# A change to a kernel

A Trainium2 kernel in raw Bass. Each change is traced through the code before it is run; then its result is given, and at the end why.

## The inputs

From the reference program:

~~~python
D_MODEL = 1024
BATCH = 1
SEQ = 512
DEPTH = 2
HEAD_DIM = 64
GROUP_HEADS = 4
GROUP_WIDTH = GROUP_HEADS * HEAD_DIM
N_MIXERS = 4
MIX_WIDTH = N_MIXERS * GROUP_WIDTH
DIFF_HALF = HEAD_DIM // 2
MLSTM_CHUNK = 64
MLSTM_CONV = 4
HGRN_KEY = 64
HGRN_CHUNK = 16
NSA_KV_DIM = HEAD_DIM
CMP_LEN = 32
CMP_STRIDE = 16
SEL_BLOCK = 64
SEL_TOPK = 16
WINDOW = 512
Q_BLOCK = 128
N_GROUPS = 4
EXPERTS_PER_GROUP = 8
TOPK_IN_GROUP = 2
D_EXPERT = 256
EPS = 1e-6
NEG_INF = -1e30
LB_FLOOR = 1e-30
F32 = jnp.float32
IN_WIDTHS = (
    GROUP_WIDTH, GROUP_WIDTH, GROUP_WIDTH,
    GROUP_WIDTH, GROUP_WIDTH, GROUP_WIDTH, GROUP_HEADS, GROUP_HEADS, GROUP_WIDTH,
    GROUP_HEADS * HGRN_KEY, GROUP_HEADS * HGRN_KEY, GROUP_WIDTH, GROUP_WIDTH,
    GROUP_WIDTH, 6 * NSA_KV_DIM, 3 * GROUP_HEADS,
)
IN_COLS = sum(IN_WIDTHS)
kernel_name = "hymba_style_diffattn_mlstm_hgrn2_nsa_hmoe"
~~~

The reference program's inputs, by name, type and shape:

~~~text
x: float32 [1, 512, 1024]
norm_mix: float32 [2, 1024]
norm_ffn: float32 [2, 1024]
w_in: float32 [2, 1024, 3476]
w_out: float32 [2, 1024, 1024]
diff_q_gain: float32 [2, 32]
diff_k_gain: float32 [2, 32]
diff_lambda: float32 [2, 4, 32]
diff_sub_gain: float32 [2, 4, 64]
mlstm_conv: float32 [2, 4, 512]
mlstm_gate_bias: float32 [2, 2, 4]
mlstm_out_gain: float32 [2, 4, 64]
hgrn_lower_bounds: float32 [2, 256]
hgrn_out_gain: float32 [2, 4, 64]
nsa_cmp_pos: float32 [2, 2, 32, 64]
nsa_cmp_w1: float32 [2, 2, 2048, 64]
nsa_cmp_w2: float32 [2, 2, 64, 64]
nsa_q_gain: float32 [2, 64]
nsa_k_gain: float32 [2, 3, 64]
nsa_out_gain: float32 [2, 4, 64]
moe_w_group: float32 [2, 1024, 4]
moe_b_group: float32 [2, 4]
moe_w_expert: float32 [2, 1024, 32]
moe_b_expert: float32 [2, 32]
moe_w_gate: float32 [2, 4, 8, 1024, 256]
moe_w_up: float32 [2, 4, 8, 1024, 256]
moe_w_down: float32 [2, 4, 8, 256, 1024]
~~~

## The kernel

This version passes the check below. Parts that the changes do not touch are left out, as marked.

~~~python
import math
from contextlib import ExitStack
import numpy as np
import concourse.bass as bass
from concourse import mybir
F32 = mybir.dt.float32
I32 = mybir.dt.int32
ALU = mybir.AluOpType
ACT = mybir.ActivationFunctionType
AX = mybir.AxisListType
LAYERS, SEQ, DIM = 2, 512, 1024
P = 128
NC = SEQ // P
KD = DIM // P
# ... lines 15 to 21 left out
NCMP = (SEQ - CMP_LEN) // CMP_STRIDE + 1
EXPERTS, GROUPS, PER_GROUP, FF = 32, 4, 8, 256
HB = 32
NB = SEQ // HB
# ... lines 26 to 64 left out
UNITS = [(i, i + 1) for i in range(0, PAIRED, 2)] + [(i,) for i in range(PAIRED, len(ITERS))]
UNIT_OF = {i: n for n, u in enumerate(UNITS) for i in u}
QK_COPIES = [[(("h", 4 * j + i), ("mask", i)) for i in range(4)] for j in range(2)] + \
    [[(("q", 2), ("gain", 1))], [(("q", 3), ("gain", 1))], [(("q", 4), ("mask", 4))], [(("q", 5), ("mask", 4))],
     [(("q", 6), ("gain", 3))], [(("q", 7), ("gain", 4))]]
ST = 1760
SLOTS = 64
BLOCKS = 48
# ... lines 73 to 79 stand in the diff
    out = []
    for k in range(-1, len(UNITS) + 2):
        if k + 1 < PAIRED // 2:
            out += [("S", i) for i in UNITS[k + 1]]
        elif k + 1 < len(UNITS) and (k + 1 - PAIRED // 2) % 2 == 0:
            out += [("S", UNITS[k + 1][0]), ("S", UNITS[k + 2][0])]
        if 0 <= k - 1 < len(UNITS):
# ... lines 87 to 92 left out
def psum_plan():
# ... lines 94 to 102 left out
    for l in range(LAYERS):
        for k in range(KD):
            add("all", (l, "ht", k))
        for g, parts in enumerate(PROJ):
            for kind, _, _, what in parts:
                if kind == "t":
# ... lines 109 to 136 left out
        for k in range(KD):
# ... lines 138 to 140 left out
        for kind, i in attention_order():
            add("all", (l, kind, i))
        for k in YT_ORDER:
            add("all", (l, "yt", k))
        for c in range(NC):
            for j in range(2):
                add("all", (l, "wo", c, j))
        for k in range(KD):
            add("all", (l, "h2", k))
        add("all", (l, "rt"))
# ... lines 151 to 164 left out
def build(nc, d, out):
    ctx = ExitStack()
    with ctx:
        def sb(name, shape, dt=F32):
            return ctx.enter_context(nc.sbuf_tensor(name, shape, dt))
        def sem(name):
            return ctx.enter_context(nc.semaphore(name))
        X = sb("X", [P, NC, DIM])
# ... lines 173 to 179 stand in the diff
            v = M[:, a:a + n]
            if len(shape) == 2:
                v = v.rearrange("p (a b) -> p a b", a=shape[0])
            if len(shape) == 3:
# ... lines 184 to 190 stand in the diff
        QKT = area(25680, [8, SEQ])
        mraw = area(21584, [4, SEQ + 3])
        mqk = area(35920, [4, SEQ])
        hqf = area(33872, [4, SEQ])
        probs = [area(13392 + 4096 * j, [4, 512]) for j in range(2)]
        negSs = [area(13392 + 4096 * j + 2048, [4, 512]) for j in range(2)]
        probT = area(37968, [2, 512])
        kcT = area(29776, [2, SEQ])
# ... lines 199 to 202 left out
        gA, gM, gMt = (area(a, [SEQ])[0:HEADS, :] for a in (37968, 38480, 34896))
        Vm = area(21584, [NC, HEADS, HD + 1])
        WT = area(22624, [2, 1280])
        D = area(33872, [2, SEQ])
        E = area(34896, [2, SEQ])
        b = area(25680, [2, SEQ])
        kk = area(26704, [2, SEQ])
        Xe = area(27728, [2, SEQ])
        qt = area(28752, [2, SEQ])
        kt = area(29776, [2, SEQ])
        kn = area(30800, [2, NC, P])
        A = area(31824, [HEADS, SEQ])
        St = M[:, 0:2048].rearrange("p (a v i) -> p a v i", a=2, v=HD)
        U = M[:, 2048:4096].rearrange("p (a v i) -> p a v i", a=2, v=HD)
        decay = M[:, 25680:27728].rearrange("p (a v i) -> p a v i", a=2, v=HD)
# ... lines 218 to 225 stand in the diff
        si = area(12340, [TABW]).bitcast(I32)
        ebt = area(12392, [TABW])[0:1, :].bitcast(I32)
        actT = area(12700, [2, P])
        rt = area(12956, [NC, 36])
        wr = area(13100, [KD, 36])
        rtmp = area(37968, [16 * EXPERTS])
        hots = area(38480, [NC, 2 * EXPERTS])
# ... lines 233 to 246 left out
        yc = area(25680, [NC, 2 * DIM])
        ident = K[:, K_ID:K_ID + P]
        caus = K[:, K_CAUS:K_CAUS + P]
        index = sb("index", [P, 2, 2], I32)
# ... lines 251 to 272 left out
        nopcell, tmp = small(1), sb("scratch", [P, 2 * HD])
        rbest, rsecond, rmark, gprob, rx1 = (small(NC) for _ in range(5))
        ghot, rx0 = small(NC, GROUPS), small(NC, GROUPS)
        hot1, hot2, l8 = (small(NC, PER_GROUP) for _ in range(3))
        rx = (rx0, rx1)
        group_logits = small(NC, GROUPS, PER_GROUP)
        rank, blk, quot = (small(2 * NC) for _ in range(3))
        ebf = small(TABW)
        which = small(2 * NC)
# ... lines 282 to 288 stand in the diff
        s = {n: sem(n) for n in names}
        full = [sem(f"bank_full{i}") for i in range(8)]
        free = [sem(f"bank_free{i}") for i in range(8)]
        x_in = [sem(f"x_in{c}") for c in range(NC)]
        yc_in = [sem(f"yc_in{c}") for c in range(NC)]
        w_in_sem = [sem(f"w_in{i}") for i in range(2)]
        moe = [{n: sem(f"{n}_{l}") for n in """tr_full tr_copied gu_full silu_done act_ready turned_full actT_ready
            y_full y_copied gather0 gather1 scatter0 scatter1 gather_index scatter_index""".split()
# ... lines 297 to 302 stand in the diff
            if n:
                eng.wait_ge(free[b], n)
            return psum[b]
        def filled(ins, key):
            ins.then_inc(full[at[key][0]], 1)
        def ready(eng, key):
            b, n = at[key]
            eng.wait_ge(full[b], n + 1)
            return psum[b]
        def release(ins, key):
            ins.then_inc(free[at[key][0]], 1)
        def copied(eng, key):
            b, n = at[key]
            eng.wait_ge(free[b], n + 1)
        def x_ready(eng, l, c=NC - 1):
            if l:
                eng.wait_ge(s["x_new"], NC * (l - 1) + c + 1)
            else:
                eng.wait_ge(x_in[c], 16)
        def pairs(eng, l):
            eng.wait_ge(s["route_ready"], l + 1)
            return eng.value_load(ebt[0:1, BLOCKS:BLOCKS + 1], min_val=1, max_val=(BLOCKS - PEEL) // 2)
        def gathered(e, u):
            return 16 * (e // 2 + 1) if isinstance(e, int) else e * 8 + (16 - 8 * u)
        def slot(e, u):
            return e % RING if isinstance(e, int) else PEEL % RING + u
        def blocks(eng, more, step):
            for e in range(PEEL):
                step(e, e % 2, e // RING + 1)
            with eng.Fori(0, more) as turn:
                for u in range(2):
                    step(turn * 2 + (PEEL + u), u, turn + (PEEL // RING + 1))
# ... lines 335 to 337 left out
        def gain_column(gain):
            kind, i = gain
            return mgain[:, i:i + 1] if kind == "mask" else C[:, C_QK + i:C_QK + i + 1]
        def qk_tile(where):
            return (hT if where[0] == "h" else QKT)[:, where[1], :]
        TILES = [[(kind, a, n, what, c) for kind, a, n, what in parts for c in range(NC if kind == "n" else 1)]
                 for parts in PROJ]
        def ptile(l, g, kind, what, c):
            return (l, "pn", g, c) if kind == "n" else (l, "pt", what)
        def last_of(l, g):
            kind, _, _, what, c = TILES[g][-1]
            return ptile(l, g, kind, what, c)
        def projected(eng, l, groups):
            for g in groups:
                for kind, _, _, what, c in TILES[g][-4:]:
                    copied(eng, ptile(l, g, kind, what, c))
        block = ctx.enter_context(nc.Block())
        @block.sync
        def _(sp):
            for c in range(NC):
                sp.dma_start(X[:, c, :], d["x"][P * c:P * (c + 1), :]).then_inc(x_in[c], 16)
            sp.dma_start(K[:, :], d["constants"]).then_inc(s["const_in"], 16)
            def load_in(l, n):
                j = l * LOADS + n
                if n >= 2:
                    ready(sp, last_of(l, n - 2))
                if n < len(W_IN):
                    a, w = W_IN[n]
                    src = d["w_in"][l, :, a:a + w].rearrange("(k p) n -> p k n", p=P)
                else:
                    w = 512
                    a = 512 * (n - len(W_IN))
                    if n == LOADS - 1:
                        ready(sp, (l, "O", len(UNITS) - 1))
                    src = d["w_out"][l, :, a:a + w].rearrange("(k p) n -> p k n", p=P)
                sp.dma_start(wring[:, j % 2, :, 0:w], src).then_inc(w_in_sem[j % 2], 16)
            def gate_up(l, e, u, x, emptied):
                m = moe[l]
                if emptied is not None:
                    sp.wait_ge(m["gu_full"], emptied)
                i = slot(e, u)
                for j, name in enumerate(("moe_w_gate", "moe_w_up")):
                    sp.dma_start(wgu[i][:, j],
                                 d[name][l, x].rearrange("e (p k) f -> p (e k) f", p=P)).then_inc(m[f"gu_in{i}"], 16)
            def down(l, e, u, x, emptied):
                m = moe[l]
                if emptied is not None:
                    sp.wait_ge(m["y_full"], emptied)
                i = slot(e, u)
                sp.dma_start(wdn[i][:, :, :], d["moe_w_down"][l, x].rearrange("e (p k) f -> p (e k) f", p=P)) \
                    .then_inc(m[f"dn_in{i}"], 16)
# ... lines 389 to 404 stand in the diff
                    gate_up(l, e, e % 2, fixed(e), e - RING + 1)
                    if e > RING:
                        down(l, e - 1, (e - 1) % 2, fixed(e - 1), e - RING)
                down(l, PEEL - 1, 1, fixed(PEEL - 1), PEEL - RING)
                more = pairs(sp, l)
                with sp.Fori(0, more) as turn:
                    for u in range(2):
                        e = turn * 2 + (PEEL + u)
                        x = bass.ds(sp.value_load(ebt[0:1, bass.ds(e, 1)], min_val=0, max_val=EXPERTS - 1), 1)
# ... lines 414 to 423 stand in the diff
                    sp.dma_start(yc[:, c, :], y_rows[4 * P * c:4 * P * (c + 1), :]
                                 .rearrange("(p j) n -> p (j n)", j=4)).then_inc(yc_in[c], 16)
            for l in range(LAYERS):
                if l:
                    x_ready(sp, l)
                sp.dma_start(R[:, :], d["rows"][l:l + 1, :].to_broadcast([P, RW])).then_inc(s["par_in"], 16)
                sp.dma_start(C[:, :], d["columns"][l]).then_inc(s["par_in"], 16)
                for n in range(LOADS):
                    if l == 0 or n >= 2:
                        load_in(l, n)
                    if n == 1:
                        for i in range(2):
                            sp.dma_start(w1[:, i], d["nsa_cmp_w1"][l, i].rearrange("(j p) m -> p j m", p=P)) \
                                .then_inc(s["w1_in"], 16)
                        sp.dma_start(w2[0:HD, :, :], d["nsa_cmp_w2"][l].rearrange("j k m -> k j m")) \
                            .then_inc(s["w1_in"], 16)
                    if n == 6:
                        ready(sp, (l, "ho", NC - 1, 1))
                        sp.dma_start(bias[:, :, :], d["alibi"].rearrange("p (n m) -> p n m", n=8)) \
                            .then_inc(s["bias_in"], 16)
                for k in range(KD):
                    ready(sp, (l, "yt", k))
                sp.dma_start(wr[:, :, 0:GROUPS], d["moe_w_group"][l].rearrange("(p k) n -> p k n", p=P)) \
                    .then_inc(s["wr_in"], 16)
# ... lines 448 to 453 stand in the diff
                load_second(l)
                load_experts(l)
            for c in range(NC):
                x_ready(sp, LAYERS, c)
                sp.dma_start(out[P * c:P * (c + 1), :], X[:, c, :]).then_inc(s["out_done"], 16)
            sp.wait_ge(s["out_done"], 16 * NC)
        @block.tensor
        def _(pe):
            def to_channels(l, name, src):
                for k in range(KD):
# ... lines 464 to 471 left out
            def project(l, g, first, end):
# ... lines 473 to 476 left out
                for kind, a, n, what, c in TILES[g][first:end]:
                    key = ptile(l, g, kind, what, c)
                    t = take(pe, key)
                    for k in range(KD):
                        if kind == "n":
                            last = pe.matmul(t[:, 0:n], hT[:, k, c * P:(c + 1) * P], w[:, k, a:a + n],
                                             start=(k == 0), stop=(k == KD - 1))
                        else:
                            last = pe.matmul(t[:, :], w[:, k, a:a + n], hT[:, k, :],
                                             start=(k == 0), stop=(k == KD - 1))
                    filled(last, key)
            def compress_hidden(l):
                pe.wait_ge(s["w1_in"], 48 * (l + 1))
                copied(pe, (l, "pt", "kv"))
# ... lines 491 to 501 left out
            def compress_out(l):
                for j in range(2):
                    t = take(pe, (l, "cc", j))
                    copied(pe, (l, "ch", j))
# ... lines 506 to 512 left out
            def compressed_scores(l):
                copied(pe, (l, "ck"))
# ... lines 515 to 523 left out
            def attend(l):
                prob, _ = scratch(l)
                for kind, i in attention_order():
                    if kind == "cp" and i == 0:
                        pe.wait_ge(s["cs_p"], l + 1)
                    t = take(pe, (l, kind, i))
                    if kind == "S":
# ... lines 531 to 534 left out
                    elif kind == "T":
# ... lines 536 to 542 left out
                    elif kind == "O":
                        m, c = ITERS[UNITS[i][0]]
                        v = MAPS[m][3]
                        copied(pe, (l, "T", i))
# ... lines 547 to 549 left out
                    elif kind == "cp":
                        for h in range(HEADS):
                            last = pe.transpose(t[0:NCMP, h * P:(h + 1) * P], Sc[:, i * HEADS + h, :], ident)
                    else:
                        copied(pe, (l, "cp", i))
# ... lines 555 to 557 left out
                    filled(last, (l, kind, i))
# ... lines 559 to 572 left out
            def mlstm_scores(l, h):
# ... lines 574 to 577 left out
                for c in range(NC):
                    t = take(pe, (l, "ms", h, c))
                    filled(pe.matmul(t[:, 0:SEQ - c * P], mqk[o:o + HD, 2 + h // 2, c * P:(c + 1) * P],
                                     mqk[o:o + HD, h // 2, c * P:SEQ], start=True, stop=True), (l, "ms", h, c))
# ... lines 582 to 607 left out
            def hgrn_updates(l):
                for hp in range(2):
                    copied(pe, (l, "hn", hp))
# ... lines 611 to 639 left out
            def route(l):
                t = take(pe, (l, "rk"))
                pe.wait_ge(s["sel_ready"], l + 1)
# ... lines 643 to 653 left out
                pe.wait_ge(s["ob_ready"], l + 1)
# ... lines 655 to 659 left out
            def experts(l):
# ... lines 661 to 671 left out
                def down(e, u, n):
                    static = isinstance(e, int)
                    pe.wait_ge(m["actT_ready"], e + 1)
                    i = slot(e, u)
                    pe.wait_ge(m[f"dn_in{i}"], n * 16)
                    if not static or e >= 2:
                        pe.wait_ge(m["y_copied"], e - 1)
                    for k in range(2):
                        for j in range(2):
                            last = pe.matmul(psum[6 + u][SLOTS * j:SLOTS * (j + 1), :],
                                             actT[:, u, SLOTS * k:SLOTS * (k + 1)],
                                             wdn[i][:, k, 512 * j:512 * (j + 1)], start=(k == 0), stop=(k == 1),
                                             tile_position=(0, SLOTS * j))
                    last.then_inc(m["y_full"], 1)
                def step(e, u, n):
# ... lines 687 to 692 left out
                    for k in range(KD):
                        for j in range(2):
                            last = pe.matmul(psum[2 + u][SLOTS * j:SLOTS * (j + 1), 0:FF],
                                             hgT[:, u, k % 4, SLOTS * (k // 4):SLOTS * (k // 4 + 1)],
                                             wgu[i][:, j, k, :],
                                             start=(k == 0), stop=(k == KD - 1), tile_position=(0, SLOTS * j))
                    last.then_inc(m["gu_full"], 1)
                    turn_tokens(e + 1, 1 - u)
                    if static and e >= 1:
                        down(e - 1, 1 - u, (e - 1) // RING + 1)
                    if not static and u:
                        down(e - 1, 0, n)
                    pe.wait_ge(s["const_in"], 16)
# ... lines 706 to 712 left out
                    if e == PEEL - 1 if static else u:
                        down(e, u, n)
                turn_tokens(0, 0)
                blocks(pe, more, step)
                pe.wait_ge(m["gather1"], more * 16 + (8 * PEEL + 16))
            pe.wait_ge(s["const_in"], 16)
            for l in range(LAYERS):
                pe.wait_ge(s["h_ready"], l + 1)
                to_channels(l, "ht", tok)
                for k in range(KD):
                    copied(pe, (l, "ht", k))
# ... lines 724 to 769 left out
                for k in range(KD):
                    copied(pe, (l, "qk", k))
                compressed_scores(l)
                projected(pe, l, (G_KS, G_AV))
                copied(pe, (l, "cc", 1))
# ... lines 775 to 778 left out
                for k in range(KD):
                    copied(pe, (l, "yt", k))
                for j in range(2):
                    loaded(l * LOADS + len(W_IN) + j)
                for c in range(NC):
                    for j in range(2):
                        w = wring[:, (l * LOADS + len(W_IN) + j) % 2]
                        t = take(pe, (l, "wo", c, j))
                        for k in range(KD):
                            last = pe.matmul(t[:, :], hT[:, k, c * P:(c + 1) * P], w[:, k, :],
                                             start=(k == 0), stop=(k == KD - 1))
                        filled(last, (l, "wo", c, j))
                pe.wait_ge(s["h2_ready"], l + 1)
                to_channels(l, "h2", h2n)
                for k in range(KD):
                    copied(pe, (l, "h2", k))
                pe.wait_ge(s["wr_in"], 32 * (l + 1))
                t = take(pe, (l, "rt"))
                for c in range(NC):
                    for k in range(KD):
                        last = pe.matmul(t[:, 36 * c:36 * c + 36], hT[:, k, c * P:(c + 1) * P], wr[:, k, :],
                                         start=(k == 0), stop=(k == KD - 1))
                filled(last, (l, "rt"))
# ... lines 802 to 804 left out
        def _(pool):
            last_h_row, last_y_row = pool.to_reg(2 * SEQ - 1), pool.to_reg(4 * SEQ - 1)
            for l in range(LAYERS):
                m = moe[l]
                more = pairs(pool, l)
                pool.wait_ge(s["h2_out"], 16 * (l + 1))
                def column(table, i, e, u, sig, n):
                    pool.tensor_copy(index[:, i, u:u + 1], table[:, bass.ds(e, 1)]).then_inc(m[sig], 1)
                    done = pool.to_reg(n)
                    pool.wait_ge(s["route_ready"], l + 1)
                    pool.wait_ge(m[sig], done)
                    return index[:, i, u:u + 1]
                def gather(e, u):
                    static = isinstance(e, int)
                    pool.wait_ge(s["route_ready"], l + 1)
                    if not static or e >= 2:
                        pool.wait_ge(m["tr_full"], e - 1)
                    at_row = gi[:, e:e + 1] if static else column(gi, 0, e, u, "gather_index", e - (PEEL + 1))
# ... lines 823 to 826 left out
                def scatter(e, u):
                    static = isinstance(e, int)
                    pool.wait_ge(s["route_ready"], l + 1)
                    pool.wait_ge(m["y_copied"], e + 1)
                    at_row = si[:, e:e + 1] if static else column(si, 1, e, u, "scatter_index", e - (PEEL - 3))
# ... lines 832 to 842 left out
                for u in range(2):
                    scatter(more * 2 + (PEEL - 2 + u), u)
        @block.scalar
        def _(act):
            sc = Steps(act, s["act_own"])
            def squares(l, first):
                for c in range(NC):
                    if first:
                        x_ready(act, l, c)
                    else:
                        for j in range(2):
                            copied(act, (l, "wo", c, j))
                    act.activation((tok if first else waste)[:, c, :], X[:, c, :], ACT.Square,
# ... lines 856 to 859 left out
            def evens(l, name, col):
                for k in range(0, KD, 2):
                    t = ready(act, (l, name, k))
                    release(act.activation(hT[:, k, :], t[:, :], ACT.Copy, scale=C[:, col + k:col + k + 1]),
                            (l, name, k))
            def qk_tiles(l, k):
                t = ready(act, (l, "qk", k))
# ... lines 867 to 869 left out
            def copies(l, g, first, end):
                for kind, a, n, what, c in TILES[g][first:end]:
                    key = ptile(l, g, kind, what, c)
                    t = ready(act, key)
                    if kind == "n":
# ... lines 875 to 882 left out
            def experts(l):
                m = moe[l]
                more = pairs(act, l)
                def outputs(e, u):
                    act.wait_ge(m["y_full"], e + 1)
# ... lines 888 to 890 left out
                def step(e, u, _):
                    static = isinstance(e, int)
                    act.wait_ge(m["gu_full"], e + 1)
                    if not static or e >= 2:
                        act.wait_ge(m["act_ready"], e - 1)
                    act.activation(sil[:, u, :], psum[2 + u][0:SLOTS, 0:FF], ACT.Silu).then_inc(m["silu_done"], 1)
# ... lines 897 to 901 left out
            act.wait_ge(s["const_in"], 16)
            for l in range(LAYERS):
                squares(l, True)
                root(l, 0, ms[:, 0:NC])
                act.wait_ge(s["par_in"], 32 * (l + 1))
# ... lines 907 to 1036 left out
        def _(dve):
# ... lines 1038 to 1042 left out
            def normalise(l, u, dst, sig):
                dve.wait_ge(s["ss"], NC * (2 * l + (u == 6) + 1))
                dve.tensor_scalar(ms[:, 0:NC], ms[:, 0:NC], 1.0 / DIM, EPS, ALU.mult, ALU.add).then_inc(s["mean"], 1)
# ... lines 1046 to 1125 left out
            def compress_squares(l):
                t = ready(dve, (l, "cc", 0))
                release(dve.tensor_copy(Kc[0:NCMP, 0, :], t[0:NCMP, 0:HD]), (l, "cc", 0))
                t = ready(dve, (l, "cc", 1))
                release(dve.tensor_copy(Vc[0:NCMP, :], t[0:NCMP, 0:HD]), (l, "cc", 1))
                copied(dve, (l, "cc", 0))
                then(mul(tmp[0:NCMP, 0:HD], Kc[0:NCMP, 0, :], Kc[0:NCMP, 0, :]))
                then(dve.tensor_reduce(ms[0:NCMP, 0:1], tmp[0:NCMP, 0:HD], AX.X, ALU.add))
# ... lines 1134 to 1141 left out
            def compress_keys(l):
                t = ready(dve, (l, "ck"))
                release(dve.tensor_copy(KcT[:, :], t[:, 0:NCMP]), (l, "ck"))
            def compressed_scores(l):
                bc = K[:, K_CMPB:K_CMPB + 16 * NCMP].rearrange("p (a n) -> p a n", n=NCMP)
                for o in range(2):
                    t = ready(dve, (l, "cs", o))
                    release(dve.tensor_tensor(Sc[:, o::2, :], t[:, 0:8 * NCMP].rearrange("p (a n) -> p a n", n=NCMP),
                                              bc[:, o::2, :], ALU.add), (l, "cs", o))
                for o in range(2):
                    copied(dve, (l, "cs", o))
                then(dve.tensor_reduce(cmx[:, :], Sc[:, :, :], AX.X, ALU.max))
# ... lines 1154 to 1156 left out
            def compressed_probabilities(l):
                dve.wait_ge(s["cs_e"], l + 1)
                dve.wait_ge(s["gsig"], 3 * (l + 1))
                then(dve.tensor_reduce(cfac[:, :], Sc[:, :, :], AX.X, ALU.add))
# ... lines 1161 to 1168 left out
            def compressed_turned(l):
                for c in range(NC):
                    t = ready(dve, (l, "cp", c))
                    release(dve.tensor_copy(PcT[0:NCMP, HEADS * c:HEADS * (c + 1), :],
                                            t[0:NCMP, :].rearrange("p (h q) -> p h q", h=HEADS)), (l, "cp", c))
            def compressed_outputs(l):
                for c in range(NC):
                    t = ready(dve, (l, "co", c))
                    release(dve.tensor_copy(Y[3][:, c, :], t[:, 0:GW]), (l, "co", c))
            def attend(l):
                dve.wait_ge(s["bias_in"], 16 * (l + 1))
                prob, negS = scratch(l)
                def negated(i):
                    m, c = ITERS[i]
                    n = (c + 1) * P
                    t = ready(dve, (l, "S", i))
                    if i >= 4:
                        dve.wait_ge(s["exp_done"], len(ITERS) * l + i - 3)
                    release(dve.tensor_tensor_reduce(
                        out=negS[:, i % 4, 0:n], in0=t[:, 0:n], in1=bias[:, MAPS[m][4], SEQ - n:SEQ],
# ... lines 1189 to 1198 left out
                def outputs(u):
                    i = UNITS[u][0]
                    m, c = ITERS[i]
                    t = ready(dve, (l, "O", u))
# ... lines 1203 to 1211 left out
                    copied(dve, (l, "O", u - 2 * NC) if m % 2 else (l, "co", c))
                    release(dve.scalar_tensor_tensor(dst, t[:, 0:HD], f, dst, ALU.mult, ALU.add), (l, "O", u))
                for k in range(len(UNITS) + 3):
# ... lines 1215 to 1226 left out
                    if k == PAIRED // 2 + 4:
                        copied(dve, (l, "O", PAIRED // 2 - 1))
                        y_squares(l, 0)
            def convolve(l):
                projected(dve, l, (G_M,))
                for j in range(4):
                    for i in range(4):
                        w = C[:, C_CONV + 4 * i + j:C_CONV + 4 * i + j + 1]
                        src = mraw[:, i, j:j + SEQ]
# ... lines 1236 to 1242 left out
            def gate_rows(l):
                t = ready(dve, (l, "gi"))
                release(dve.tensor_scalar(gA[:, :], t[0:HEADS, :], C[0:HEADS, C_GB:C_GB + 1], None, ALU.add),
                        (l, "gi"))
                t = ready(dve, (l, "gf"))
                release(dve.tensor_scalar(gM[:, :], t[0:HEADS, :], C[0:HEADS, C_GB + 1:C_GB + 2], None, ALU.add),
                        (l, "gf"))
                copied(dve, (l, "gf"))
# ... lines 1251 to 1253 left out
                then(dve.tensor_tensor_scan(gMt[:, :], K[0:HEADS, K_IOTA + PER_GROUP - 1:K_IOTA + PER_GROUP].to_broadcast([HEADS, SEQ]), gM[:, :], 0.0,
# ... lines 1255 to 1258 left out
            def gate_columns(l):
                t = ready(dve, (l, "gc"))
# ... lines 1261 to 1268 left out
            def mlstm_weights(l, h):
                mb = ready(dve, (l, "mb", h))
                def weights(c):
                    n = SEQ - c * P
                    i = NC * h + c
                    dve.wait_ge(s["me"], NC * HEADS * l + i + 1)
                    t = ready(dve, (l, "ms", h, c))
# ... lines 1276 to 1278 left out
                    copied(dve, (l, "ms", h, c))
                    mul(w[:, 0:P], w[:, 0:P], caus).then_inc(s["w_ready"], 1)
                for c in range(NC):
                    n = SEQ - c * P
# ... lines 1283 to 1285 left out
                    ins = dve.tensor_scalar(D[:, c % 2, 0:n], mb[:, c * P:SEQ], gcol[:, 0, c, h:h + 1], 0.0,
# ... lines 1287 to 1294 left out
            def mlstm_out(l, h):
                t = ready(dve, (l, "mo", h))
# ... lines 1297 to 1306 left out
                copied(dve, (l, "mo", h))
                then(mul(msq, y, y))
                dve.tensor_reduce(y_columns(ms, 1)[:, :, h:h + 1], msq, AX.X, ALU.add)
# ... lines 1310 to 1331 left out
            def hgrn_gates(l):
                _, lf, om, df = (lbc[:, i, :] for i in range(4))
                ready(dve, (l, "ch", 1))
# ... lines 1335 to 1344 left out
            def hgrn_levels(l):
                dve.wait_ge(s["hln"], 2 * (l + 1))
                then(dve.tensor_tensor(qt[:, :, :], qt[:, :, :], Xe[:, :, :], ALU.add))
                for i in range(2):
                    last = dve.tensor_tensor_scan(b[:, i, :], K[:, K_SEG:K_SEG + SEQ], qt[:, i, :], 0.0,
# ... lines 1350 to 1353 left out
                def products(lev):
                    mask = K[:, K_LVL + lev * P:K_LVL + (lev + 1) * P].bitcast(I32) \
                        .rearrange("p (o t) -> p o t", o=1).to_broadcast([P, NC, P])
                    for h in range(HEADS):
                        t = ready(dve, (l, "ha", lev, h))
# ... lines 1359 to 1361 left out
                for lev in range(1, LEVELS + 2):
                    if lev <= LEVELS:
                        w = HB >> (lev - 1)
                        bv, xv = (flat(v).rearrange("p (n w) -> p n w", w=w) for v in (b, Xe))
                        seam = bv[:, :, w // 2 - 1:w // 2].to_broadcast([P, 2 * SEQ // w, w // 2])
# ... lines 1367 to 1386 left out
                dve.tensor_copy(dec[:, :, 1:NB], qt[:, :, HB - 1:SEQ - HB:HB])
# ... lines 1388 to 1393 left out
                for j in range(P // HB):
                    copied(dve, (l, "hu", j))
                for hp in range(2):
                    last = dve.tensor_tensor_scan(M[:, 1024 * hp:1024 * (hp + 1)],
                                                  M[:, 25680 + 1024 * hp:25680 + 1024 * (hp + 1)],
                                                  M[:, 2048 + 1024 * hp:2048 + 1024 * (hp + 1)],
# ... lines 1400 to 1404 left out
            def y_squares(l, m):
                then(mul(ysq, Y[m], Y[m]))
                then(dve.tensor_reduce(y_columns(ms, m), ysq.rearrange("p c (h w) -> p c h w", w=HD), AX.X, ALU.add))
# ... lines 1408 to 1413 left out
            def output_norms(l):
                dve.tensor_scalar(ms[:, 104:136], ms[:, 104:136], 1.0 / HD, EPS, ALU.mult, ALU.add) \
                    .then_inc(s["mean"], 1)
                copied(dve, (l, "O", len(UNITS) - 1))
# ... lines 1418 to 1429 left out
            def route(l):
                t = ready(dve, (l, "rt"))
                release(dve.tensor_tensor(rt[:, :, :], t[:, 0:36 * NC].rearrange("p (c n) -> p c n", c=NC),
                                          R[:, R_BG:R_BG + 36].rearrange("p (o n) -> p o n", o=1)
                                          .to_broadcast([P, NC, 36]), ALU.add), (l, "rt"))
                copied(dve, (l, "rt"))
# ... lines 1436 to 1438 left out
                def first_best(v, n, best, hot):
                    then(dve.tensor_reduce(best, v, AX.X, ALU.max))
                    then(dve.tensor_tensor(hot, v, col(best, n), ALU.is_equal))
                    then(mul(hot, hot, desc[:, :, PER_GROUP - n:].to_broadcast([P, NC, n])))
                    then(dve.tensor_reduce(rmark, hot, AX.X, ALU.max))
                    then(dve.tensor_tensor(hot, hot, col(rmark, n), ALU.is_equal))
                first_best(rt[:, :, 0:GROUPS], GROUPS, rbest, ghot)
                dve.tensor_tensor(rx[0], rt[:, :, 0:GROUPS], col(rbest, GROUPS), ALU.subtract).then_inc(s["rt_x"], 1)
                dve.wait_ge(s["rt_e"], 2 * l + 1)
                then(dve.tensor_reduce(gprob, rx[0], AX.X, ALU.add))
                then(dve.reciprocal(gprob, gprob))
                gh4 = ghot.rearrange("p c (g o) -> p c g o", o=1).to_broadcast([P, NC, GROUPS, PER_GROUP])
                then(mul(group_logits[:, :, :, :], rt[:, :, GROUPS:].rearrange("p c (g e) -> p c g e", g=GROUPS), gh4))
                then(dve.tensor_reduce(l8, group_logits[:, :, :, :].rearrange("p c g e -> p c e g"), AX.X, ALU.add))
# ... lines 1453 to 1466 left out
                dve.tensor_tensor(selsum[:, :, :], hots[:, :, 0:EXPERTS], hots[:, :, EXPERTS:], ALU.add) \
                    .then_inc(s["sel_ready"], 1)
                then(mul(oblk8, hots8[:, :, :], K[:, K_BLK:K_BLK + EXPERTS].rearrange("p (o e) -> p o e", o=1)
                         .to_broadcast([P, 2 * NC, EXPERTS])))
                then(dve.tensor_reduce(which, oblk8, AX.X, ALU.add))
                t = ready(dve, (l, "rk"))
                release(dve.tensor_copy(rk[:, :, :].rearrange("p a b -> p (a b)"), t[:, 0:(NC + 1) * EXPERTS]),
                        (l, "rk"))
                copied(dve, (l, "rk"))
# ... lines 1476 to 1480 left out
                then(dve.tensor_reduce(nblk, cmp, AX.X, ALU.add))
# ... lines 1482 to 1490 left out
                dve.tensor_reduce(rank, oslot[:, :, 0:EXPERTS], AX.X, ALU.add)
                then(dve.tensor_reduce(blk, oblk8, AX.X, ALU.add))
                c8 = rtmp[:, 0:56].rearrange("p (a b) -> p a b", b=7)
                then(dve.tensor_tensor(c8, up(rank, 7), thr.to_broadcast([P, 8, 7]), ALU.is_ge))
                then(dve.tensor_reduce(quot, c8, AX.X, ALU.add))
# ... lines 1496 to 1504 left out
                mul(oblk[:, :, 1, :], oblk[:, :, 2, :], up(K[:, K_T4:K_T4 + 8], TABW)).then_inc(s["ob_ready"], 1)
# ... lines 1506 to 1510 left out
                then(dve.tensor_reduce(ebf[0:1, EXPERTS:BLOCKS], eb, AX.X, ALU.add))
# ... lines 1512 to 1515 left out
                then(dve.tensor_reduce(ebf[0:1, BLOCKS:BLOCKS + 1], rtmp[0:1, 0:more // 2 - 1], AX.X, ALU.add))
# ... lines 1517 to 1519 left out
                t = ready(dve, (l, "rb"))
                release(dve.tensor_copy(tab[:, :, :].rearrange("p a b -> p (a b)"), t[:, 0:3 * TABW]), (l, "rb"))
                copied(dve, (l, "rb"))
# ... lines 1523 to 1529 left out
                dve.tensor_copy(si, tab[:, 1, :]).then_inc(s["route_ready"], 1)
            def experts(l):
                m = moe[l]
                more = pairs(dve, l)
                gain = C[:, C_NF:C_NF + KD].rearrange("p (j k o) -> p k j o", j=2, o=1) \
                    .to_broadcast([P, 4, 2, SLOTS])
                def tokens(e, u):
                    static = isinstance(e, int)
                    dve.wait_ge(m["tr_full"], e + 1)
                    if not static or e >= 2:
                        dve.wait_ge(m["gu_full"], e - 1)
# ... lines 1541 to 1543 left out
                def step(e, u, _):
                    tokens(e + 1, 1 - u)
                    dve.wait_ge(m["silu_done"], e + 1)
                    if not isinstance(e, int) or e >= 2:
                        dve.wait_ge(m["turned_full"], e - 1)
                    mul(act_rows[:, u, :], sil[:, u, :], psum[2 + u][SLOTS:P, 0:FF]).then_inc(m["act_ready"], 1)
                    dve.wait_ge(m["turned_full"], e + 1)
                    if not isinstance(e, int) or e >= 2:
                        dve.wait_ge(m["y_full"], e - 1)
# ... lines 1553 to 1558 stand in the diff
                        ins = dve.scalar_tensor_tensor(X[:, c, :], yc[:, c, DIM * j:DIM * (j + 1)], w[:, c:c + 1],
                                                       X[:, c, :], ALU.mult, ALU.add)
                        if j == 0:
                            then(ins)
                    ins.then_inc(s["x_new"], 1)
            dve.wait_ge(s["const_in"], 16)
            for l in range(LAYERS):
                for c in range(NC):
                    x_ready(dve, l, c)
                normalise(l, 0, tok, s["h_ready"])
                dve.wait_ge(s["par_in"], 32 * (l + 1))
# ... lines 1570 to 1580 left out
                copied(dve, (l, "ho", NC - 1, 1))
# ... lines 1582 to 1586 left out
                copied(dve, (l, "gc"))
# ... lines 1588 to 1601 left out
                for k in range(1, KD, 2):
# ... lines 1603 to 1607 left out
                for c in range(NC):
                    for j in range(2):
                        t = ready(dve, (l, "wo", c, j))
                        x = X[:, c, 512 * j:512 * j + 512]
                        release(dve.tensor_tensor(x, x, t[:, :], ALU.add), (l, "wo", c, j))
                normalise(l, 6, h2n, s["h2_ready"])
# ... lines 1614 to 1618 left out
def _constants():
# ... lines 1620 to 1638 left out
    k[:, K_SEG:K_SEG + SEQ] = np.arange(SEQ) % HB != 0
# ... lines 1640 to 1651 left out
    k[:, K_WAIT:K_WAIT + TABW] = np.where(turn < PEEL + 2, np.maximum(turn - RING + 1, 0), turn - 1)
    for i in range(6):
        k[:, K_MASK + i] = p // HALF == i if i < 4 else p // HD == i - 4
    d = (p[:, None] + (SEQ - P) - np.arange(SEQ)[None, :]).astype(np.float32)
    al = np.stack([np.where(d >= 0, -sl * d, np.float32(NEG)) for sl in np.concatenate([diff, nsa])], 1)
    return k, al.reshape(P, -1).astype(np.float32)
def _layout(v):
    rows = np.concatenate([v[n].reshape(LAYERS, -1) for n in (
        "nsa_k_gain", "moe_b_group", "moe_b_expert", "diff_lambda")], 1)
    cols = np.zeros((LAYERS, P, CW), np.float32)
    for l in range(LAYERS):
        cols[l, :, C_NM:C_NM + KD] = v["norm_mix"][l].reshape(KD, P).T
        cols[l, :, C_NF:C_NF + KD] = v["norm_ffn"][l].reshape(P, KD)
        cols[l, :, C_CONV:C_CONV + 16] = v["mlstm_conv"][l].reshape(4, 4, P).transpose(2, 1, 0).reshape(P, 16)
        cols[l, :, C_POS:C_POS + 32] = v["nsa_cmp_pos"][l].reshape(2, 16, P).transpose(2, 0, 1).reshape(P, 32)
        cols[l, :, C_LB:C_LB + 4] = v["hgrn_lower_bounds"].reshape(LAYERS, 2, P).transpose(2, 0, 1).reshape(P, 4)
# ... lines 1668 to 1673 left out
        cols[l, :, C_OG:C_OG + KD] = out_gain.reshape(KD, P).T
    return rows, cols
def kernel(**inputs):
# ... lines 1677 to 1681 left out
    arrays["x"] = v["x"].reshape(SEQ, DIM)
    for n in ("moe_w_gate", "moe_w_up", "moe_w_down"):
        arrays[n] = v[n].reshape(LAYERS, EXPERTS, *v[n].shape[3:])
    arrays["rows"], arrays["columns"] = _layout(v)
    arrays["constants"], arrays["alibi"] = _constants()
    d = {n: nc.dram_tensor(n, a.shape, mybir.dt.from_np(a.dtype), kind="ExternalInput").ap()
         for n, a in arrays.items()}
    out = nc.dram_tensor("out", (SEQ, DIM), F32, kind="ExternalOutput").ap()
    build(nc, d, out)
    r = run_bass_kernel_spmd(nc, [arrays], core_ids=[0])
    return r.results[0]["out"].reshape(1, SEQ, DIM)
~~~

## The check

Each version is built for the chip and then run in the instruction-level simulator with its race detector on. The run must end, and the outputs must be finite and agree with the reference within bounds. A version can fail by a data race, a semaphore race, a deadlock, NaN or inf, wrong values, a read of memory that it has not written, or a refusal by the build. The simulator fills memory that was never written with NaN and refuses most reads of bytes that still belong to an earlier tile. The race detector takes semaphore waits and drains, with what follows from them, as order. Queue order serves between TensorE's matmuls and transposes, except in the row-tile case below; on another engine it does not order a compute instruction's write after an earlier compute instruction's read, whatever the distance. It also counts as data races, when nothing orders them, two engines on one PSUM bank and 32-partition quadrant, reads included; two matmuls from different row tiles of one tiling mode into one bank and quadrant; and two Pool instructions in which different Q7 cores both read or both write the same 16 partitions, the cores being counted from each operand's start partition. A wait on an engine's compute instruction covers its earlier compute instructions. Most reads of SBUF or PSUM bytes last written under another tensor's name are refused, padding included.

## Change 1, to the kernel above

~~~diff
--- before.py
+++ after.py
@@ -73,7 +73,7 @@
 TABW = BLOCKS + 4
 OUTSIDE = 8192
 PEEL = 32
-RING = 6
+RING = 7
 WOFF = [0, 512, 896, 1152]
 ROOTS = 7
 def attention_order():
@@ -173,7 +173,7 @@
         K = sb("K", [P, KW_ALL])
         R = sb("R", [P, RW])
         C = sb("C", [P, CW])
-        M = sb("area", [P, 43104])
+        M = sb("area", [P, 44112])
         st = sb("stats", [P, ST])
         def area(a, shape):
             n = int(np.prod(shape))
@@ -184,7 +184,7 @@
                 v = v.rearrange("p (a b c) -> p a b c", a=shape[0], b=shape[1])
             return v
         tok = area(0, [NC, DIM])
-        hT = area(39008, [KD, SEQ])
+        hT = area(40016, [KD, SEQ])
         Pn = area(4096, [NC, PW])
         wring = area(13392, [2, KD, 512])
         bias = area(29776, [8, 512])
@@ -218,8 +218,10 @@
         ysq = area(0, [NC, GW])
         msq = area(25184, [NC, HD])
         Y = [Pn[:, :, a:a + GW] for a in Y_AT]
-        wgu = [area(a, [2, KD, FF]) for a in (0, 6144, 25680, 31824, 39008, 17488)]
-        wdn = [area(a, [2, DIM]) for a in (4096, 10240, 29776, 35920, 13392, 15440)]
+        wgu = [area(a, [2, KD, FF]) for a in (0, 6144, 25680)] + [X[:, :, :].rearrange("p c (k f) -> p (c k f)", f=FF)
+                                                                  .rearrange("p (j k f) -> p j k f", j=2, f=FF)] + \
+            [area(a, [2, KD, FF]) for a in (31824, 40016, 17488)]
+        wdn = [area(a, [2, DIM]) for a in (4096, 10240, 29776, 13392, 35920, 37968, 15440)]
         h2n = area(17488, [NC, DIM])
         waste = area(21584, [NC, DIM])
         gi = area(12288, [TABW]).bitcast(I32)
@@ -282,7 +284,7 @@
         wait = small(TABW)[0:1, :].bitcast(I32)
         oblk8 = small(2 * NC, EXPERTS)
         assert at_st[0] <= ST
-        names = """h2_ready h2_out sel_ready ob_ready route_ready x_new const_in par_in w1_in bias_in wr_in out_done
+        names = """x_out x_back h2_ready h2_out sel_ready ob_ready route_ready x_new const_in par_in w1_in bias_in wr_in out_done
             act_own dve_own ss mean root h_ready qkn_ready ck_n cs_x cs_e cs_p mixed gsig exp_done
             lam_d lam_e conv_m silu_m gate_a gate_b gate_r en_d vm_ready md me w_ready
             lb_a lb_b hsig hF hln hx he hqk hst hq_in u_zero y_ready rt_x rt_e""".split()
@@ -297,6 +299,7 @@
                 + [f"{n}{i}" for n in ("gu_in", "dn_in") for i in range(RING)]}
                for l in range(LAYERS)]
         h_rows = nc.dram_tensor("h_rows", (2 * SEQ, 512), F32, kind="Internal").ap()
+        x_rows = nc.dram_tensor("x_rows", (SEQ, DIM), F32, kind="Internal").ap()
         y_rows = nc.dram_tensor("y_rows", (4 * SEQ, 512), F32, kind="Internal").ap()
         def take(eng, key):
             b, n = at[key]
@@ -389,16 +392,25 @@
             def fixed(e):
                 return slice(e, e + 1)
             def load_first(l):
-                for e in range(4):
+                for e in (0, 1, 2, 4):
                     gate_up(l, e, e % 2, fixed(e), None)
                     down(l, e, e % 2, fixed(e), None)
+            def park(l):
+                for c in range(NC):
+                    for j in range(2):
+                        copied(sp, (l, "wo", c, j))
+                sp.dma_start(x_rows.rearrange("(c p) n -> p c n", p=P), X[:, :, :]).then_inc(s["x_out"], 16)
+                down(l, 3, 1, fixed(3), None)
+                down(l, 6, 0, fixed(6), None)
             def load_second(l):
-                down(l, 4, 0, fixed(4), None)
+                sp.wait_ge(s["x_out"], 16 * (l + 1))
+                gate_up(l, 3, 1, fixed(3), None)
+                ready(sp, (l, "rt"))
+                gate_up(l, 5, 1, fixed(5), None)
+                sp.wait_ge(s["h2_out"], 16 * (l + 1))
+                gate_up(l, 6, 0, fixed(6), None)
+                sp.wait_ge(s["route_ready"], l + 1)
                 down(l, 5, 1, fixed(5), None)
-                ready(sp, (l, "rt"))
-                gate_up(l, 4, 0, fixed(4), None)
-                sp.wait_ge(s["h2_out"], 16 * (l + 1))
-                gate_up(l, 5, 1, fixed(5), None)
             def load_experts(l):
                 m = moe[l]
                 for e in range(RING, PEEL):
@@ -414,10 +426,14 @@
                         emptied = sp.value_load(wait[0:1, bass.ds(e, 1)], min_val=PEEL - RING + 1, max_val=BLOCKS)
                         gate_up(l, e, u, x, emptied)
                         down(l, e, u, x, emptied)
-                sp.wait_ge(m["y_full"], PEEL - 2)
+                sp.wait_ge(m["y_full"], PEEL - 4)
                 if l + 1 < LAYERS:
-                    for i in range(2):
-                        load_in(l + 1, i)
+                    load_in(l + 1, 1)
+                sp.wait_ge(m["gu_full"], PEEL)
+                sp.dma_start(X[:, :, :], x_rows.rearrange("(c p) n -> p c n", p=P)).then_inc(s["x_back"], 16)
+                sp.wait_ge(m["y_full"], PEEL)
+                if l + 1 < LAYERS:
+                    load_in(l + 1, 0)
                 for u in range(2):
                     sp.wait_ge(m[f"scatter{u}"], more * 16 + 8 * PEEL)
                 for c in range(NC):
@@ -448,6 +464,7 @@
                 sp.dma_start(wr[:, :, GROUPS:], d["moe_w_expert"][l].rearrange("(p k) n -> p k n", p=P)) \
                     .then_inc(s["wr_in"], 16)
                 load_first(l)
+                park(l)
                 sp.wait_ge(s["h2_ready"], l + 1)
                 sp.dma_start(h_rows.rearrange("(c p t) n -> p c (t n)", p=P, t=2), h2n[:, :, :]) \
                     .then_inc(s["h2_out"], 16)
@@ -1553,6 +1570,7 @@
                     dve.tensor_copy(actT[:, u, :], psum[4 + u][:, 0:P]).then_inc(m["actT_ready"], 1)
                 tokens(0, 0)
                 blocks(dve, more, step)
+                dve.wait_ge(s["x_back"], 16 * (l + 1))
                 for c in range(NC):
                     dve.wait_ge(yc_in[c], 16 * (l + 1))
                     for j, w in enumerate((gprob, rx[1])):
~~~

### Trace

1. The diff, in order.
 - `RING` goes 6 to 7, which feeds `slot`, `blocks`, `K_WAIT`, and the per-slot `gu_in`/`dn_in` semaphores.
 - `area` grows from 43104 to 44112 floats, and `hT` moves from 39008 to 40016.
 - `wgu`/`wdn` get seven entries. `wgu[3]` is a view of `X`, and `wdn[5]` is at 37968.
 - Semaphores `x_out`, `x_back` and DRAM `x_rows` are new.
 - `load_first` takes 0, 1, 2, 4; `park` is new; `load_second` is reordered.
 - The tail of `load_experts` has new waits, `load_in` order 1 then 0, and a reload of `X`.
 - `park(l)` is called after `load_first`, and the vector engine gains a wait on `x_back`.

2. Ring arithmetic. In the dynamic part `slot` gives `PEEL % RING + u`: 32 % 7 = 4, so slots 4 and 5. Static users of slot 4 are 4, 11, 18, 25, and of slot 5 are 5, 12, 19, 26: four each. The dynamic count is `turn + (PEEL // RING + 1)` = turn + 5, the fifth load first. Static e = 31 is slot 3, fifth use, and 31 // 7 + 1 = 5. The counts agree.

3. Does `K_WAIT` still name the right predecessor? For turn 32 it gives 32 - 7 + 1 = 26, and slot 4's previous user 25 leaves `gu_full` and `y_full` at 26. For 33 it gives 27, after user 26. For 34 it gives 33, after user 32. The `min_val=PEEL - RING + 1` is 26. Consistent.

4. Is every block loaded once? Gate/up: 0, 1, 2, 4 in `load_first`, 3, 5, 6 in `load_second`, then 7 to 31. Down: 0, 1, 2, 4 first, 3 and 6 in `park`, 5 in `load_second`. Then `if e > RING` gives 7 at e = 8, up to 30 at e = 31, and `down(l, PEEL - 1, ...)` gives 31. For e = 8, `down` of 7 waits `y_full` 1, the release of slot 0. At e = 31 block 30 waits 24, after block 23. Complete, no duplicates.

5. Layout. Slot 0: 0..4096 and 4096..6144. Slot 1: 6144..10240, 10240..12288. Slot 2: 25680..29776, 29776..31824. Slot 3: `X`, 13392..15440. Slot 4: 31824..35920, 35920..37968. Slot 5: 40016..44112, 37968..40016. Slot 6: 17488..21584, 15440..17488. None overlap, and 40016 + 4096 = 44112 ends the area exactly. `gi` to `wr` occupy 12288..13388, untouched.

6. `load_first` blocks 0, 1, 2, 4 now write the same eight address ranges that 0 to 3 wrote before. Its point in the stream is unchanged, so these waits still cover the same earlier users.

7. `park`: can it store a half-updated `X`? It waits `copied(sp, (l, "wo", c, j))` for all eight tiles. Those are released by the `tensor_tensor` adds that write `X[:, c, ...]`, so all adds have finished. `down` of 3 and 6 then overwrite 13392..17488, half 0 of `wring`. The releases follow `ready`, so the `wo` matmuls that read either half have completed. Ordered.

8. Can block 3's gate/up land in `X` while something reads the residual? Its readers are the store, ScalarE's squares and VectorE's normalise. The store is covered by `sp.wait_ge(s["x_out"], 16 * (l + 1))`. `load_second` also runs after `sp.wait_ge(s["h2_ready"], l + 1)`; normalise itself waits `s["ss"]` for NC*(2l+2), all the squares. Most of normalise is left out, but TensorE reads all of `h2n` on that same signal. This closes on a semaphore rather than queue position, which is what the Trainium skill's DMA page requires between dependent transfers.

9. The view. `X` is [128, 4, 1024], flattened to 4096 and split as [2, 8, 256]; 2·8·256 = 4096. Each DMA destination `[:, j]` is [128, 8, 256], partitions on dim 0. TensorE reads `wgu[i][:, j, k, :]` as a 256-column moving operand in SBUF. The bytes remain under the name `X`, so no foreign-name read arises.

10. Other loads in `load_second`. Gate/up 5 at 40016 lies over the new `hT`; `ready(sp, (l, "rt"))` means the routing matmuls have read it. Gate/up 6 lies over `h2n`: TensorE's reads precede `rt`, and the row store is covered by `h2_out` at 16(l+1). Down 5 overlays `rtmp` and `hots`, so it waits `route_ready`, incremented by VectorE's last `tensor_copy(si, ...)`. TensorE's `rb` result is copied earlier. Layouts on lines 233 to 246 are left out, but the printed later consumers read `gi`, `si`, `ebt`, `wait`, `gprob` and `rx`.

11. Could those waits form a cycle? Route needs `rt`, `rk`, `rb`; `wr` was issued before `load_first`. `park` needs the output weights, issued in the `LOADS` loop. Nothing in route waits for an expert load. Pool needs `h2_out`, already issued. No cycle.

12. Tail. `y_full` 28 means block 27, the last user of slot 6, is finished; its gate/up preceded its down. `load_in(l + 1, 1)` targets half (LOADS + 1) % 2, which is 17488 if `LOADS` is even. `LOADS` and `W_IN` are left out; with an odd count it would strike `wdn[3]` before block 31. That parity cannot be read here, though the new order 1 then 0 matches an even count. Half 0 waits `y_full` 32, after blocks 31 (slot 3) and 27 (slot 6).

13. Reload. `gu_full` 32 says block 31's gate/up matmuls, last readers of `X` as weights, are complete, and their load before them. `x_rows` was landed before `x_out` passed. VectorE waits `x_back` 16(l+1) before its first add. In layer 1, `park` overwrites `x_rows` only after `x_back`, `x_new` and the new `wo` copies, so the old read is finished. Each new semaphore has one DMA in flight.

14. `yc` at 25680..33872 overlaps slot 2 and the first half of slot 4's gate/up. Its loads follow the waits on all scatters, `more * 16 + 8 * PEEL` each, hence after every output and its matmuls. Closed.

15. Space: 44112·4 = 176448 bytes, X 16384, stats 7040, scratch 512, index 16: 200400. The SBUF page of the Trainium skill gives about 208 KiB, leaving about 12,400 bytes for K, R, C and any unprinted tensors. Their widths are left out, so no total can be formed; growth is 4032 bytes. Six semaphores are added, against the 256 on the core, of which some are reserved.

16. The riskiest new access is the expert weights in `X`. It is closed by `x_out` and `h2_ready` before, `gu_full` 32 and `x_back` after. Remaining doubt sits in unseen widths, `LOADS` parity and unseen areas near the moved `hT`. No printed line gives a fault, so the forecast is a pass.

Verdict before the run: it passes the check (chance of passing: 77 in 100).

### Result

The version failed with a data race.

~~~text
RaceCondition: Single-core race (core 0)
WRITE(area) without proper synchronization with prior op WRITE(area) that updates dn_in3_0 to 80, but this WRITE only waited on dn_in3_0 >= 64. Both are SDMA packets (numbered per (queue, engine) ring, over the whole run, in the order their producers registered them): prior is packets on HWDGE queue of SP (qSPDynamicHW) engines 0,1,2,3,4,5,6,7,8,9,10,11,12,13,14,15 (#121 on engine 0); current is packets on HWDGE queue of SP (qSPDynamicHW) engines 0,1,2,3,4,5,6,7,8,9,10,11,12,13,14,15 (#128 on engine 0): same ring (engine 0), but no packet from #121 up to (not including) #128 carries DMB or WB, [cut]
Prior Instruction I-255 :  SP DMACopy wait:S[y_full_0]>=25 out=[dt.float32@area_set+13392:[[44112, 128], [1, 2048]]] in=[dt.float32@moe_w_down_set+8126464:[[2048, 128], [1, 2048]]] queue=qSPDynamicHW mode=Copy oob_is_err=True cce_op=AluOpType.bypass single_packet=False ant_dge_precooked=True  update:S[dn_in3_0]+=16
Current Instruction I-354 :  SP DMACopy wait:S[y_full_0]>=28 out=[dt.float32@area_set+13392:[[44112, 128], [512, 8], [1, 512]]] in=[dt.float32@w_in_set+3561224:[[3476, 128], [444928, 8], [1, 512]]] queue=qSPDynamicHW mode=Copy oob_is_err=True cce_op=AluOpType.bypass single_packet=False ant_dge_precooked=True  update:S[w_in0]+=16
~~~

## Trying a fix

The message names two writes at area+13392. I-255 is `down` of block 31: it waits `y_full` 25 and raises `dn_in3` to 80, the fifth use of slot 3. I-354 waits `y_full` 28, raises `w_in0` and reads 1800 columns into layer 1, so it is `load_in(l + 1, 1)`. It uses half 0 of `wring`; since `j = LOADS + 1`, `LOADS` is odd. The tail added by change 1 assumes an even count. `y_full` 28 covers slot 6, whose gate/up weights fill half 1, but not `wdn[3]`. A repair must load half 0 only after `y_full` 32. Exchanging the two load indices does that and keeps the early load of the half that 28 covers. The printed message is cut within its ring explanation.

~~~diff
--- before.py
+++ after.py
@@ -429,10 +429,10 @@
                 sp.wait_ge(m["y_full"], PEEL - 4)
                 if l + 1 < LAYERS:
-                    load_in(l + 1, 1)
+                    load_in(l + 1, 0)
                 sp.wait_ge(m["gu_full"], PEEL)
                 sp.dma_start(X[:, :, :], x_rows.rearrange("(c p) n -> p c n", p=P)).then_inc(s["x_back"], 16)
                 sp.wait_ge(m["y_full"], PEEL)
                 if l + 1 < LAYERS:
-                    load_in(l + 1, 0)
+                    load_in(l + 1, 1)
                 for u in range(2):
                     sp.wait_ge(m[f"scatter{u}"], more * 16 + 8 * PEEL)
~~~

Load 0 of layer 1 now targets 17488..21584, last used as gate/up weights by block 27 and free at `y_full` 28. Load 1 targets 13392..17488 and waits for `y_full` 32, after blocks 27 and 31. Each half keeps its semaphore and count, and no space changes. The residual reload or the layer 1 reuse of the moved areas could still hide a fault, though their printed waits close. A pass is likely. Chance of passing: 88 in 100.

The patched version passed the check.

The run confirms that exchanging the two load indices removes the race, and that no second fault shows in the check; the patched version was not run on a chip. It cures the fault: half 0 is now refilled behind `y_full` 32 and half 1 behind 28. It adds no wait and gives up no part of the change, since one early load remains. The printed code shows no other place to mend. The two changed calls were run only together.

## Why change 1 failed

The deciding rule is on the DMA page of the Trainium skill: a shared ring does not order a write after an earlier write; the completion semaphore does. Before the change, one wait for `y_full` 30 covered the last users of both halves, so parity did not matter. Likely the dynamic loop ran one pair, since a third dynamic block waits for 33. With one pair, a chip's block 31 matmul could read `w_in` bytes, or the late `down` write of block 31 could land over the new `w_in` columns.

The trace in hindsight. Step 12 reached the place: "with an odd count it would strike `wdn[3]` before block 31". It then let "the new order 1 then 0 matches an even count" stand as support, taking the change's own intent as evidence of its correctness; step 16 passed it on as mere doubt. With the odd count, step 12's "Half 0 waits `y_full` 32" is false, since that wait stood before the load into half 1, and so is step 16's "No printed line gives a fault".

The printed code points to an odd count. `probs` has two versions at `13392 + 4096 * j`, the bases of the two halves, and attention picks by layer with `scratch(l)`. The last load alone waits for the final `"O"`, so it is likely the one that lands in the scratch half. Its half is (l * LOADS + LOADS - 1) % 2. With an even `LOADS` that is half 1 in both layers and a choice by layer would be pointless; with an odd one it alternates. The body of `scratch` is not printed, so this is an inference, which the message's `w_in0` confirms as to the parity. The patched version, which follows the odd count, passes.

The slot counts of step 2 and the ranges of step 5 hold.

To carry over. When ring slots are laid over a double buffer indexed by a running count, work out the count's parity, from other uses of the halves if its value is not at hand, and check each early refill against the last user of every slot inside that half. Where the parity stays unknown, a wait that covers the last users of both halves is safe.
